# A change to a kernel

A Trainium2 kernel in raw Bass. Each change is traced through the code before it is run; then its result is given, and at the end why.

## The inputs

From the reference program:

~~~python
D_MODEL = 1024
BATCH = 1
SEQ = 512
DEPTH = 1
MLA_HEADS = 4
QK_NOPE = 128
QK_ROPE = 64
V_HEAD = 128
Q_LORA = 256
KV_LORA = 256
QK_HEAD = QK_NOPE + QK_ROPE
MLA_WIDTH = MLA_HEADS * V_HEAD
HG_HEADS = 4
HG_DK = 128
HG_DV = 128
HG_FDIM = HG_HEADS * HG_DK
HG_WIDTH = HG_HEADS * HG_DV
CHUNK = 64
D_MIX = MLA_WIDTH + HG_WIDTH
D_FF = -(-8 * D_MODEL // (3 * 256)) * 256
PLE_DIM = 256
ROPE_THETA = 10000.0
EPS = 1e-6
Q_BLOCK = 128
IN_SIZES = (Q_LORA, KV_LORA, QK_ROPE, HG_FDIM, HG_FDIM, HG_FDIM, HG_WIDTH, HG_WIDTH)
D_IN = sum(IN_SIZES)
IN_SPLITS = tuple(int(v) for v in np.cumsum(IN_SIZES)[:-1])
CHUNK_2 = 128
RET_HEADS = 4
RET_DK = 128
RET_DV = 256
RET_QK_W = RET_HEADS * RET_DK
RET_V_W = RET_HEADS * RET_DV
SGU_GROUPS = 4
SGU_W = 1024
SGU_GW = SGU_W // SGU_GROUPS
D_FF_2 = 2816
CONV_W = 3
ROPE_BASE = 10000.0
IN_SPLITS_2 = (RET_QK_W, RET_QK_W, RET_V_W, RET_V_W, SGU_W, SGU_W, D_MODEL, D_MODEL)
IN_W = sum(IN_SPLITS_2)
_drawn_inputs = setup_inputs
def setup_inputs(seed=0):
    out = dict(first_inputs(seed))
    for name, value in second_inputs(seed + 1).items():
        if name != "x":
            out[name + "_2"] = value
    return out
def setup_inputs(seed=0):
    import zlib
    import numpy as np
    out = dict(_drawn_inputs(seed))
    spreads = {}
    factors = {'g_qa': 8.0,
     'g_kva': 7.536,
     'g_qn': 8.0,
     'g_kn': 8.0,
     'lb_param': 64.0,
     'g_ple': 200.0,
     'sgu_ln_b_2': 141.113,
     'b_spatial_2': 138.977,
     'conv_b_2': 48.056,
     'g_hgo': 8.0,
     'g_ffn': 6.804,
     'g_pre_mix_2': 12.14,
     'sgu_ln_g_2': 53.878,
     'g_post_mix_2': 35.559,
     'g_pre_ffn_2': 18.945,
     'g_post_ffn_2': 39.094,
     'w_ple_gate': 3.7,
     'ret_decay_logit_2': 8.0}
    for name, (base, spread) in spreads.items():
        noise = np.random.default_rng([zlib.crc32(name.encode()), seed]).standard_normal(out[name].shape)
        drawn = base * np.exp(spread * noise) if base else spread * noise
        out[name] = __import__('jax').numpy.asarray(drawn.astype(out[name].dtype))
    for name, factor in factors.items():
        out[name] = (out[name] * factor).astype(out[name].dtype)
    return out
~~~

## The kernel

This version passes the check below. Parts that the changes do not touch are left out, as marked.

~~~python
import numpy as np
import concourse.bass as bass
from concourse import mybir
F32, F32R, I32 = mybir.dt.float32, mybir.dt.float32r, mybir.dt.int32
ALU, ACT, AX = mybir.AluOpType, mybir.ActivationFunctionType, mybir.AxisListType
COMPUTE = (mybir.EngineType.PE, mybir.EngineType.Activation, mybir.EngineType.DVE)
SP_ONLY = (mybir.EngineType.SP,)
P = 128
S = 512
D = 1024
KT = D // P
TT = S // P
EPS = 1e-6
HEADS = 4
NOPE, ROPE, VH = 128, 64, 128
QK = NOPE + ROPE
LORA = 256
HG_CHUNK = 64
NCH = S // HG_CHUNK
# ... lines 20 to 63 left out
    after = np.maximum(n - m, 0)
    before = np.maximum(m - n, 0)
# ... lines 66 to 74 left out
class Mark:
    def __init__(self, sem, base, i=None, step=0):
        self.sem, self.base, self.i, self.step = sem, base, i, step
    def value(self):
        return self.base if self.i is None else self.i * self.step + self.base
    def before(self):
        return Mark(self.sem, self.base - self.step, self.i, self.step)
    def last(self, rounds):
        return Mark(self.sem, self.base + (rounds - 1) * self.step)
class Queue:
    def __init__(self, nc, engine, name):
        self.nc, self.e, self.sem, self.count, self.i, self.step = nc, engine, nc.alloc_semaphore(name), 0, None, 0
        self.seen = {}
    def wait(self, *marks):
        for m in marks:
            if m is None:
                continue
            key = (m.sem.name, m.i is None)
# ... lines 93 to 95 left out
            self.e.wait_ge(m.sem, m.value())
    def done(self, ins):
        ins.then_inc(self.sem, 1)
        self.count += 1
        return Mark(self.sem, self.count, self.i, self.step)
    def do(self, fn, *args, after=(), **kw):
        self.wait(*after)
        return self.done(fn(*args, **kw))
    def now(self):
        return Mark(self.sem, self.count, self.i, self.step)
def program(nc, x, p, positions, g_mix, w_in, g_qa, g_kva, w_qb, w_kvb, g_qn, g_kn, lb_param, g_hgo, w_o,
# ... lines 107 to 112 left out
    T, A, V, G, SP = nc.tensor, nc.scalar, nc.vector, nc.gpsimd, nc.sync
# ... lines 114 to 118 left out
    def sb(name, shape, dt=F32, at=None):
        size = int(np.prod(shape[1:])) * 4
        if at is None:
            at = top[0]
            top[0] += (size + 31) // 32 * 32
            assert not limit or top[0] <= limit[0]
        return nc.alloc_sbuf_tensor_at(name, shape, dtype=dt, offset=at)
    xT = sb("residual", [P, KT, S])
    raw = [sb(f"slab_raw{j}", [P, SLAB]) for j in range(2)]
    w_hi = [sb(f"slab_hi{j}", [P, SLAB], F32R) for j in range(2)]
    w_lo = [sb(f"slab_lo{j}", [P, SLAB], F32R) for j in range(2)]
    h_base = top[0]
    h_hi = sb("h_hi", [P, KT, S], F32R)
    h_lo = sb("h_lo", [P, KT, S], F32R)
    cs = sb("const_small_sb", [P, 2 * P + 12])
    ident, ones, ccol = cs[:, 0:P], cs[:, P:2 * P], cs[:, 2 * P:]
    eps_col, halfpi_col, freq_col, sign_col = (ccol[:, k:k + 1] for k in range(4))
    cols = sb("param_cols", [P, 3 * P])
    dcol = sb("decay_cols", [P, 8 * 10])
    rcol = sb("rstd_cols", [P, 32])
    xcol = sb("x_rstd_cols", [P, TT])
    xrow = sb("x_rstd_rows", [P, S])
    NT = 8
    tmp = [sb(f"tmp{j}", [P, S]) for j in range(NT)]
    tmp_end = top[0]
    arena = top[0] + 2048
    limit.append(arena)
    BLK = S * 4
    assert arena + 44 * BLK <= nc.sbuf_usable_end, (arena, nc.sbuf_usable_end)
    def slot(name, first, n, dt=F32, shape=None):
        assert first + n <= 44
        return sb(name, shape or [P, n, S], dt, at=arena + first * BLK)
# ... lines 151 to 153 left out
    bank = [nc.alloc_psum_tensor(f"bank{b}", [P, S], F32) for b in range(8)]
# ... lines 155 to 165 left out
    landed = [nc.alloc_semaphore(f"slab_landed{j}") for j in range(2)]
    s_hi = nc.alloc_semaphore("slab_hi_done")
    s_lo = nc.alloc_semaphore("slab_lo_done")
    s_tile = nc.alloc_semaphore("slab_products")
    s_evac = [nc.alloc_semaphore(f"bank_read{b}") for b in range(4)]
# ... lines 171 to 176 left out
    def load_slab(columns, *srcs, i=None, per_round=2):
# ... lines 178 to 182 left out
        k = srcs[0].shape[1]
        dst = raw[g % 2][:, 0:k * columns].rearrange("p (k c) -> p k c", k=k)
        at = 0
        for src in srcs:
            n = int(np.prod(src.shape[2:]))
            SP.dma_start(dst[:, :, at:at + n] if len(srcs) > 1 else dst, src).then_inc(landed[g % 2], 16)
            landings[g % 2] += 16
            at += n
        landing[g] = landings[g % 2]
    def load_loop(rounds, *sources):
        first = stream["loaded"]
        with nc.Fori(0, rounds, engines=SP_ONLY) as i:
            for src in sources:
                load_slab(SLAB // src(i).shape[1], src(i), i=i, per_round=len(sources))
# ... lines 197 to 202 left out
    def split_slab(slabs_per_round=2):
# ... lines 204 to 206 left out
        if g >= 2:
            A.wait_ge(s_tile, at_round(2 * (g - 1), 2 * slabs_per_round))
        A.activation(w_hi[g % 2][:, :], raw[g % 2][:, :], ACT.Copy).then_inc(s_hi, 1)
        V.wait_ge(s_hi, at_round(g + 1, slabs_per_round))
        V.tensor_tensor(w_lo[g % 2][:, :], raw[g % 2][:, :], w_hi[g % 2][:, :].bitcast(F32),
                        ALU.subtract).then_inc(s_lo, 1)
    def slab_parts(slabs_per_round=2):
        g = stream["used"]
        stream["used"] += 1
        T.wait_ge(s_lo, at_round(g + 1, slabs_per_round))
        return g, w_hi[g % 2], w_lo[g % 2]
    def three(psum, a_hi, a_lo, b_hi, b_lo, start, stop, skip=False):
        T.matmul(psum, a_hi, b_hi, start=start, stop=False, skip_group_check=skip)
        T.matmul(psum, a_hi, b_lo, start=False, stop=False, skip_group_check=skip)
        return T.matmul(psum, a_lo, b_hi, start=False, stop=stop, skip_group_check=skip)
    def use_bank(b):
        if loop["i"] is None:
            pe.wait(*free[b])
        if uses[b]:
            T.wait_ge(s_evac[b], at_round(uses[b], 1))
        uses[b] += 1
    class Product:
        def __init__(self, b, ready):
            self.b, self.ready, self.ps = b, ready, bank[b]
        def wait(self, *qs):
            for q in qs:
                q.e.wait_ge(s_tile, self.ready)
    def products_fm(src_hi=None, src_lo=None, per=2, ready=None):
# ... lines 235 to 240 left out
        def product(k, t):
            ins = three(bank[banks[t]][:, :], hv[:, k, t * P:(t + 1) * P], lv[:, k, t * P:(t + 1) * P],
                        src_hi[:, k, :], src_lo[:, k, :], k == 0, k == KT - 1)
            if k == KT - 1:
                ins.then_inc(s_tile, 1)
# ... lines 246 to 255 left out
    def products_tm(per=2):
# ... lines 257 to 259 left out
        for t in range(2):
# ... lines 261 to 267 left out
            last.then_inc(s_tile, 1)
# ... lines 269 to 273 left out
    class Loop:
        def __init__(self, n, slabs=2, bank_uses=1, **counts):
            self.n, self.slabs, self.bank_uses, self.counts = n, slabs, bank_uses, counts
        def __enter__(self):
# ... lines 278 to 284 left out
            self.base = [q.count for q in queues]
# ... lines 286 to 289 left out
        def __exit__(self, *e):
            if e[0] is None:
# ... lines 292 to 299 left out
                for q, k, b0 in zip(queues, ("pe", "act", "dve", "pool"), self.base):
                    said[k] = q.count - b0
                wrong = {k: v for k, v in said.items() if v != self.counts.get(k, 0)}
                assert not wrong, said
                for q, b0 in zip(queues, self.base):
                    q.count = b0 + (q.count - b0) * self.n
# ... lines 306 to 308 left out
    def dma(dst, src, sem, e=G):
        return e.dma_start(dst, src).then_inc(sem, 16)
# ... lines 311 to 314 left out
    def sum_rows(dst, sq, ready, first, last, clear, which=None):
        pe.wait(*ready)
        for t in range(TT):
            ins = T.matmul(dst[:, t:t + 1], sq[:, t * P:(t + 1) * P], which or ones[:, 0:1], start=clear and t == 0,
                           stop=last, skip_group_check=True)
        return pe.done(ins)
    def rstd_cols(dst, sums, n, ready):
        m = act.do(A.activation, dst, sums, ACT.Sqrt, bias=eps_col, scale=1.0 / n, after=ready)
        return dve.do(V.reciprocal, dst, dst, after=(m,)), m
    def spread(b, rcols, dtile, ready, busy=()):
# ... lines 325 to 328 left out
        return pe.do(T.matmul, bank[b][:, :], ones, dtile, start=True, stop=True, after=(m,))
    def sum_tiles(marks, first=0):
        m = marks[0]
        for k in range(1, len(marks)):
            m = dve.do(V.tensor_tensor, tmp[first][:, :], tmp[first][:, :], tmp[first + k][:, :], ALU.add,
                       after=(m, marks[k]))
        return m
    class Norm:
# ... lines 337 to 343 left out
        def tile(self, k, ready):
            m = act.do(A.activation, h_hi[:, k, :], xT[:, k, :], ACT.Identity, scale=col(self.gname, k),
                       after=(*(self.busy if k == 0 else ()), ready))
            self.parts.append(dve.do(V.scalar_tensor_tensor, h_lo[:, k, :], xT[:, k, :], col(self.gname, k),
                                     h_hi[:, k, :].bitcast(F32), ALU.mult, ALU.subtract, after=(m,)))
# ... lines 349 to 369 left out
    def scaled_tm(prod, dst, tok, fn):
        prod.wait(act)
        src = prod.ps[:, :].rearrange("p (u c) -> p u c", u=2)
        A.activation(dst[:, 0, :], src[:, 0, :], fn, scale=xcol[:, tok:tok + 1])
        return read_last(prod, A.activation, dst[:, 1, :], src[:, 1, :], fn, scale=xcol[:, tok + 1:tok + 2])
# ... lines 375 to 378 left out
    def ago(q, k):
        return None if q.i is None else Mark(q.sem, q.count + k - q.step, q.i, q.step)
# ... lines 381 to 384 left out
    def split_tile(t_ap, ready, hi_ap, lo_ap, busy=()):
        am = act.do(A.activation, hi_ap, t_ap, ACT.Copy, after=(*ready, *busy))
        return dve.do(V.tensor_tensor, lo_ap, t_ap, hi_ap.bitcast(F32), ALU.subtract, after=(am,))
    d_const, d_rows, d_rows_a, d_x = (
        nc.alloc_semaphore(n) for n in ("consts_landed", "rows_landed", "rows_landed_from_act", "x_landed"))
    c1 = slot("const_mix1_sb", 43, 1, shape=[P, 3 * P + P])
    perm, maskf, maskb = c1[:, 0:P], c1[:, P:2 * P], c1[:, 2 * P:3 * P]
    x_tm = slot("x_tm", 0, 8, shape=[P, TT, D])
    rows = slot("param_rows", 8, 1, shape=[P, 3, P])
    rows_zero = dve.do(V.memset, rows[:, :, :], 0.0)
    dma(cs[:, :], const_small, d_const, SP)
    for t in range(TT):
        dma(x_tm[:, t, :], x[0, t * P:(t + 1) * P, :], d_x, SP)
    load_slab(CW, weight_cols(w_in, 0))
    G.wait_ge(dve.sem, rows_zero.base)
    A.wait_ge(dve.sem, rows_zero.base)
    row_loads = [0, 0]
    def load_rows(dst, src):
        k = int(row_loads[0] > row_loads[1])
        dma(dst, src, (d_rows, d_rows_a)[k], (G, A)[k])
        row_loads[k] += 1
    for name, ap in (("g_mix", g_mix), ("g_qa", g_qa), ("g_kva", g_kva), ("g_qn", g_qn[:, 0:NOPE]),
# ... lines 407 to 409 left out
        load_rows(rows[r:r + src.shape[0], 0, :], src)
    for name, src in (("g_hgo", g_hgo.rearrange("a h d -> (a h) d")),
# ... lines 412 to 416 left out
        load_rows(rows[r:r + src.shape[0], 0, :], src)
# ... lines 418 to 438 left out
    load_slab(HEADS * QK, *[qb_cols[:, :, hd, 0:NOPE] for hd in range(HEADS)],
              *[qb_cols[:, :, hd, NOPE:QK] for hd in range(HEADS)])
    load_slab(CW, weight_cols(w_in, z0 + 7 * CW))
    load_slab(HEADS * 2 * P, w_kvb.rearrange("(k p) c -> p k c", p=P))
# ... lines 443 to 459 left out
    T.wait_ge(d_const, 16)
    A.wait_ge(d_const, 16)
    V.wait_ge(d_const, 16)
    T.wait_ge(d_x, 16 * TT)
    x_ready = []
    for k in range(KT):
        b = take((4, 5, 6, 7))
        for t in range(TT):
            m = T.transpose(bank[b][:, t * P:(t + 1) * P], x_tm[:, t, k * P:(k + 1) * P], ident)
        m = pe.done(m)
# ... lines 470 to 475 left out
    T.wait_ge(d_rows, 16 * row_loads[0])
    T.wait_ge(d_rows_a, 16 * row_loads[1])
    b = take()
    for blk in range(3):
        m = T.transpose(bank[b][:, blk * P:(blk + 1) * P], rows[:, blk, :], ident)
    cols_ready = dve.do(V.tensor_copy, cols[:, :], bank[b][:, 0:3 * P], after=(pe.done(m),))
# ... lines 482 to 484 left out
    d_c1 = nc.alloc_semaphore("mix1_consts_landed")
    G.wait_ge(pe.sem, pe.count)
    dma(c1[:, 0:3 * P], const_mix1[:, 0:3 * P], d_c1)
    zt = slot("z", 0, 20)
    v_hg = zt[:, 12:16, :]
    c_raw = slot("c_raw", 20, 4)
    cq_hi, cq_lo, ckv_hi, ckv_lo = (slot(n, 32 + 2 * k, 2, F32R)
# ... lines 492 to 494 left out
    kr_raw = slot("kr_raw", 24, 1)
# ... lines 496 to 509 left out
    last.then_inc(s_tile, 2)
    V.wait_ge(s_tile, 2 * g + 2)
# ... lines 512 to 516 left out
        read = sum_rows(bank[b][:, TT * j:TT * (j + 1)], tmp[2 * j][:, :], (sum_tiles(m[2 * j:2 * j + 2], 2 * j),),
                        True, True, j == 0)
    r, m = rstd_cols(rcol[:, 0:2 * TT], bank[b][:, 0:2 * TT], LORA, (read,))
    free[b] = (m,)
    c_parts = []
    for j, gname in enumerate(("g_qa", "g_kva")):
        b = take()
        rr = spread(b, rcol[:, TT * j:TT * (j + 1)], tmp[2 * j + 1], (r,))
        for k in range(2):
            kk = 2 * j + k
            hm = dve.do(V.scalar_tensor_tensor, tmp[4 + kk][:, :], c_raw[:, kk, :], col(gname, k), bank[b][:, :],
# ... lines 528 to 533 stand in the diff
    m = dve.do(V.tensor_tensor, lower, L0, L1, ALU.max, after=(cols_ready,))
    a0 = dve.do(V.tensor_tensor, e0, L0, lower, ALU.subtract, after=(m,))
    a1 = dve.do(V.tensor_tensor, e1, L1, lower, ALU.subtract, after=(m,))
    m0 = act.do(A.activation, e0, e0, ACT.Exp, after=(a0,))
    m1 = act.do(A.activation, e1, e1, ACT.Exp, after=(a1,))
    m = dve.do(V.tensor_tensor, e1, e0, e1, ALU.add, after=(m0, m1))
    m = dve.do(V.reciprocal, e1, e1, after=(m,))
    m = dve.do(V.tensor_tensor, lower, e0, e1, ALU.mult, after=(m,))
    low_ready = dve.do(V.tensor_scalar, one_minus, lower, -1.0, 1.0, ALU.mult, ALU.add, after=(m,))
    with Loop(3) as i:
        for s2 in range(2):
            split_slab()
            tiles = products_fm()
            for t in range(2):
                scaled(tiles[t], tile_at(zt, i, 4, 2 * s2 + t))
    z_ready = evac_marks()
    tiles = products_tm()
# ... lines 551 to 578 stand in the diff
        b = take((4, 5, 6))
        m = pe.do(T.matmul, bank[b][:, :], perm, t, start=True, stop=True, after=ready)
        sw = dve.do(V.tensor_tensor, tmp[tb][:, :], bank[b][:, :], sin1, ALU.mult, after=(m, tables))
        free[b] = (sw,)
        m = dve.do(V.tensor_tensor, t, t, cos1, ALU.mult, after=(m, sw))
        return dve.do(V.tensor_tensor, t, t, tmp[tb][:, :], ALU.add, after=(m, sw))
    def hi_out(tiles, s2):
        for t in range(2):
            scaled_tm(tiles[t], v_hg[:, 2 * t:2 * t + 2, s2 * CW:(s2 + 1) * CW], 2 * t, ACT.Identity)
    for k in range(HEADS):
        hq_ready = act.do(A.activation, zt[:, k, :], zt[:, k, :], ACT.Silu, after=z_ready)
# ... lines 590 to 605 left out
    kr_sq = squares(kr_raw[:, 0, :], z_ready + [m2], [(HEADS + hd, lower_half, True, False) for hd in range(HEADS)])
# ... lines 607 to 609 left out
    hv, lv = (w[:, 0:2 * HEADS * QK].rearrange("p (k c) -> p k c", k=2) for w in (hi, lo))
    pe.wait(c_parts[1])
    q_ready = []
    for t in range(6):
# ... lines 614 to 617 left out
        if t in (2, 5):
            m.then_inc(s_tile, 1)
            m = Mark(s_tile, 2 * g + 1 + (t == 5))
        else:
            m = pe.done(m)
        dst = q_nope[:, t, :] if t < HEADS else q_rope[:, t - HEADS, :]
        e = dve.do(V.tensor_copy, dst, bank[b][:, :], after=(m,))
        jobs = ([(t, all_rows, True, False)] if t < HEADS else
                [(2 * (t - HEADS), lower_half, False, True), (2 * (t - HEADS) + 1, upper_half, False, True)])
# ... lines 627 to 632 left out
    for k in range(8):
        f = zt[:, 4 + k, :]
        m = act.do(A.activation, f, f, ACT.Sigmoid)
        f_ready.append(dve.do(V.tensor_scalar, f, f, one_minus[:, k:k + 1], lower[:, k:k + 1], ALU.mult, ALU.add,
# ... lines 637 to 641 left out
    hv, lv = (w[:, :].rearrange("p (k h c) -> p k h c", k=2, h=HEADS) for w in (hi, lo))
    pe.wait(c_parts[3])
    k_ready, v_ready = [], []
    for t in range(HEADS):
# ... lines 646 to 649 left out
        m = pe.done(m)
        e = dve.do(V.tensor_copy, k_nope[:, t, :], bank[b][:, :], after=(m,))
        squares(k_nope[:, t, :], (e,), [(HEADS + t, all_rows, False, True)])
# ... lines 653 to 655 left out
    for t in range(TT):
        b = take((4, 5, 6))
        tok = slice(t * P, (t + 1) * P)
        for k in range(2):
            m = three(bank[b][:, :].rearrange("p (h c) -> p h c", h=HEADS), ckv_hi[:, k, tok], ckv_lo[:, k, tok],
                      hv[:, k, :, P:2 * P], lv[:, k, :, P:2 * P], k == 0, k == 1)
        if t in (1, 3):
            m.then_inc(s_tile, 1)
            m = Mark(s_tile, 2 * g + 1 + (t == 3))
        else:
            m = pe.done(m)
# ... lines 667 to 670 left out
        e = act.do(A.activation, v_mla[:, t, :], bank[b][:, :], ACT.Copy, after=(m, Mark(s_tile, 2 * g)))
# ... lines 672 to 674 left out
    order = [n for hd in range(HEADS) for n in (hd, HEADS + hd)]
    def head_rows(at):
        n = order[at]
        b = row_bank[n] = 4 + at % 4
        claim(b)
        dt = tmp[at % 4]
        dt_free[n] = spread(b, rcol[:, TT * n:TT * (n + 1)], dt, (r_all, *((dt_free[order[at - 4]],) if at >= 4 else ())))
    def head_scaled(n):
        hd, is_k = n % HEADS, n >= HEADS
# ... lines 684 to 686 left out
        m1 = dve.do(V.scalar_tensor_tensor, t, t, col("g_kn" if is_k else "g_qn"), bank[b][:, :], ALU.mult, ALU.mult,
                    after=(rr, (k_ready if is_k else q_ready)[hd]))
        if is_k:
            m2 = dve.do(V.tensor_tensor, k_rope[half, hd // 2, :], kr_raw[half, 0, :], bank[b][half, :], ALU.mult,
                        after=(rr, KR))
        else:
            t = q_rope[half, hd // 2, :]
            m2 = dve.do(V.scalar_tensor_tensor, t, t, col("g_qn_rope")[half, :], bank[b][half, :], ALU.mult, ALU.mult,
                        after=(rr, q_ready[HEADS + hd // 2]))
        free[b] = (m1, m2)
        head_ready[n] = (m1, m2)
# ... lines 698 to 702 left out
    for at in range(4):
        head_rows(at)
# ... lines 705 to 707 left out
    h_read = Mark(s_tile, 2 * stream["used"])
    for at in range(4):
        head_scaled(order[at])
    pair_rotated(0)
    for at in range(4, 8):
        head_rows(at)
# ... lines 714 to 716 left out
    for at in range(4, 8):
        head_scaled(order[at])
    pair_rotated(1)
    log_f = [sb(f"log_f{k}", [P, S], at=h_base + (4 + k + 4 * (k // 4)) * BLK)[:, :] for k in range(8)]
    lf_ready = [act.do(A.activation, log_f[k], zt[:, 4 + k, :], ACT.Ln, after=(f_ready[k], h_read)) for k in range(8)]
    for k in range(HEADS):
        hg_done = act.do(A.activation, zt[:, 16 + k, :], zt[:, 16 + k, :], ACT.Silu, after=hg_ready)
    reset = slot("reset", 24, 1)[:, 0, :]
    d_reset = nc.alloc_semaphore("reset_landed")
    G.wait_ge(dve.sem, dve.count)
    dma(reset, const_mix1[:, 3 * P:3 * P + S], d_reset)
    p_t = slot("weights_t", 36, 4)
    scale = QK ** -0.5
    mcol = sb("softmax_cols", [P, 2, 4])
    pv_done, exp_read, copied = None, {}, {}
    units = [(hd, j) for hd in range(HEADS) for j in range(TT)]
    score, attn_ready = {}, []
    def scores(u):
        hd, j = units[u]
        b = 4 + u % 2
        claim(b)
        qt = slice(j * P, (j + 1) * P)
        half = slice(ROPE * (hd % 2), ROPE * (hd % 2 + 1))
        pe.wait(*head_ready[hd], *head_ready[HEADS + hd])
        T.matmul(bank[b][:, :], q_nope[:, hd, qt], k_nope[:, hd, :], start=True, stop=False)
        m = pe.done(T.matmul(bank[b][:, :], q_rope[half, hd // 2, qt], k_rope[half, hd // 2, :], start=False, stop=True))
        c = mcol[:, u % 2, :]
        m = dve.do(V.reduce_max, c[:, 0:1], bank[b][:, :], AX.X, after=(m,))
        m = dve.do(V.tensor_scalar, c[:, 1:2], c[:, 0:1], -scale, None, ALU.mult, after=(m,))
        w = tmp[u % 2]
        m = act.do(A.activation, w[:, :], bank[b][:, :], ACT.Exp, bias=c[:, 1:2], scale=scale, accum_out=c[:, 2:3],
                   after=(m, exp_read.get(u - 2)))
        free[b] = (m,)
        score[u] = m
# ... lines 751 to 754 left out
    def transposed(u):
# ... lines 756 to 759 left out
        for kb in range(TT):
            m = T.transpose(bank[b][:, kb * P:(kb + 1) * P], tmp[u % 2][:, kb * P:(kb + 1) * P], ident)
        m = exp_read[u] = pe.done(m)
# ... lines 763 to 766 left out
    def values(hd):
# ... lines 768 to 770 left out
        for kb in range(TT):
            m = T.matmul(bank[b][:, :], v_mla[:, kb, hd * VH:(hd + 1) * VH], p_t[:, kb, :], start=kb == 0,
                         stop=kb == TT - 1)
        m = pe.done(m)
        am = act.do(A.activation, h_hi[:, hd, :], bank[b][:, :], ACT.Copy, after=(m,))
        e = dve.do(V.tensor_tensor, h_lo[:, hd, :], bank[b][:, :], h_hi[:, hd, :].bitcast(F32), ALU.subtract, after=(am,))
# ... lines 777 to 780 left out
    a_t = slot("gla_scores", 31, 1)[:, 0, :]
    kd_t = slot("gla_keys_t", 42, 1)[:, 0, :].rearrange("p (j d) -> p j d", j=TT)
    st = sb("gla_states", [P, NCH, P], at=tmp_end - 2 * BLK)
    decs = sb("gla_decay", [P, 2, NCH])
# ... lines 785 to 790 left out
    def prepare(n):
# ... lines 792 to 795 left out
        if back:
            m = dve.do(V.tensor_tensor_scan, bb[:, ::-1], reset, bb[:, ::-1], 0.0, ALU.mult, ALU.add,
                       after=(lf_ready[k],))
        else:
            m = dve.do(V.tensor_tensor_scan, bb, reset, bb, 0.0, ALU.mult, ALU.add, after=(lf_ready[k],))
        at = lambda x: chunks(bb)[:, :, x:x + 1].broadcast_to([P, NCH, HG_CHUNK])
        m_mid = dve.do(V.tensor_tensor, chunks(ki), chunks(bb), at(mid), ALU.subtract, after=(m, *scores_read))
        m_last = dve.do(V.tensor_tensor, chunks(kd), at(last), chunks(bb), ALU.subtract, after=(m,))
        m_k = act.do(A.activation, f, f, ACT.Identity, scale=-1.0, bias=ccol[:, 4:5])
        e1 = act.do(A.activation, qi, ki, ACT.Exp, after=(m_mid, *scores_read))
        e2 = act.do(A.activation, ki, ki, ACT.Exp, scale=-1.0, after=(e1,))
# ... lines 807 to 811 left out
    def decayed(n):
# ... lines 813 to 815 left out
        m1 = dve.do(V.tensor_tensor, qi, qi, q, ALU.mult, after=(e1, hq_ready))
        m3 = dve.do(V.tensor_tensor, kd, kd, k, ALU.mult, after=(e3, m_k))
        m2 = dve.do(V.tensor_tensor, k, ki, k, ALU.mult, after=(e2, m3))
        m4 = dve.do(V.tensor_tensor, qb, qb, q, ALU.mult, after=(e4,))
        stage[n] = (m2, m3, m4, e5)
    def intra(n):
        m2, m3, m4, e5 = stage[n]
        k = zt[:, 4 + 4 * (n % 2) + n // 2, :]
        claim(6)
        pe.wait(m2)
        for j in range(TT):
            sl = slice(j * P, (j + 1) * P)
            m = T.matmul(bank[6][:, sl], k[:, sl], qi[:, sl], start=j == 0, stop=True, skip_group_check=True)
        m = pe.done(m)
# ... lines 830 to 836 left out
        for j in range(TT):
            m = T.transpose(bank[2][:, j * P:(j + 1) * P], kd[:, j * P:(j + 1) * P], ident)
        m = pe.done(m)
# ... lines 840 to 844 left out
    def state(n):
# ... lines 846 to 853 left out
        for half in range(2):
            rws = slice(HG_CHUNK * half, HG_CHUNK * (half + 1))
            first = True
            for c in (c for c in range(NCH) if c % 2 == half and c in order):
                j = c // 2
                m = T.matmul(bank[bs[half]][:, j * P:(j + 1) * P], kd_t[rws, j, :], v_hg[rws, j, cols_v],
                             start=first, stop=True, skip_group_check=True)
                first = False
        m = kv_done = pe.done(m)
        prev = None
        for c in order:
# ... lines 865 to 868 left out
            else:
                prev = dve.do(V.scalar_tensor_tensor, st[:, to, :], st[:, c, :], decs[:, n % 2, c:c + 1], kv,
                              ALU.mult, ALU.add, after=(prev, e5))
# ... lines 872 to 875 left out
    def outputs(n):
# ... lines 877 to 883 left out
        for j in range(TT):
            sl = slice(j * P, (j + 1) * P)
            m = T.matmul(bank[7][:, sl], v_hg[:, j, cols_v], a_t[:, sl], start=not back and j == 0, stop=False,
                         skip_group_check=True)
        for c in range(NCH):
# ... lines 889 to 891 left out
            m = T.matmul(bank[7][:, sl], st[:, c, :], qb[:, sl], start=False, stop=True, skip_group_check=True)
        read = pe.done(m)
# ... lines 894 to 903 left out
        m = sum_rows(bank[3][:, 0:TT], zt[:, 8 + hd, :], (norm_stage[hd],), True, True, True)
        r, m = rstd_cols(rcol[:, TT * hd:TT * (hd + 1)], bank[3][:, 0:TT], P, (m,))
        free[3] = (m,)
        norm_stage[hd] = r
    def head_output(hd):
        claim(3)
        r = spread(3, rcol[:, TT * hd:TT * (hd + 1)], zt[:, 8 + hd, :], (norm_stage[hd],))
        o = zt[:, 4 + hd, :]
        m = dve.do(V.scalar_tensor_tensor, o, o, col("g_hgo", hd), bank[3][:, :], ALU.mult, ALU.mult, after=(r,))
        free[3] = (m,)
        m = dve.do(V.tensor_tensor, o, o, zt[:, 16 + hd, :], ALU.mult, after=(m, hg_done))
# ... lines 915 to 925 stand in the diff
        weights(2 * n)
        if prev_head is not None:
            head_squares(prev_head)
        if n:
            transposed(2 * n - 1)
        kv_read = state(n)
        scores(2 * n + 1)
        if n < 2 * HEADS - 1:
            decayed(n + 1)
        weights(2 * n + 1)
        if prev_head is not None:
            head_sums(prev_head)
# ... lines 938 to 943 stand in the diff
    head_squares(HEADS - 1)
    head_sums(HEADS - 1)
    transposed(2 * n + 1)
    values(HEADS - 1)
    head_output(HEADS - 1)
    mix_ready = attn_ready + [mix_ready[HEADS + hd] for hd in range(HEADS)]
    x_marks = []
    with Loop(2) as i:
        for s2 in range(2):
            split_slab()
            tiles = products_fm(ready=mix_ready if s2 == 0 else None)
            for t in range(2):
                tiles[t].wait(dve)
                xt = tile_at(xT, i, 4, 2 * s2 + t)
                x_marks.append(read_last(tiles[t], V.tensor_tensor, xt, xt, tiles[t].ps[:, :], ALU.add))
    x_marks = [Mark(m.sem, m.base + r * m.step) for r in range(2) for m in x_marks]
    norm = Norm("g_ffn", x_marks, (Mark(s_tile, 2 * stream["used"]), dve.now()))
    hid_hi, hid_lo = slot("hid_hi", 0, FT, F32R), slot("hid_lo", FT, FT, F32R)
    def swiglu(i, r0, norm):
        for s2 in range(2):
            split_slab()
            tiles = first_products(norm) if norm and s2 == 0 else products_fm()
            for t in range(2):
# ... lines 967 to 978 left out
                dve.do(V.tensor_tensor, tile_at(hid_lo, i, 2, 2 * r0 + t), h_t, hh, ALU.subtract, after=(am,))
    rounds(FT // 2, swiglu, norm, act=4, dve=4)
    def down(hid_hi, hid_lo, more, last_round):
        whole = dve.now()
        pe.wait(Mark(dve.sem, dve.count - last_round))
# ... lines 984 to 986 left out
        def products(first_tile, start, stop, per=2):
            g, hi, lo = slab_parts(per)
            hv, lv = (w[:, :].rearrange("p (k c) -> p k c", k=2) for w in (hi, lo))
            for n in range(KT):
# ... lines 991 to 993 left out
                if n % 4 == 3:
                    last.then_inc(s_tile, 1)
            return g
        split_slab()
        products(lambda t, k: t[:, k, :], True, False)
        rounds = FT // 4 - 1
        with Loop(rounds, bank_uses=0) as i:
            for s2 in range(2):
                split_slab()
                products(lambda t, k: tile_at(t, i, 4, 2 + 2 * s2 + k), False, False)
        for s2 in range(2):
            if more or s2 == 0:
                split_slab()
            if s2 == 1:
# ... lines 1008 to 1013 stand in the diff
        if n < 4:
            V.wait_ge(done[n].sem, done[n].base)
            V.tensor_tensor(xT[:, n, :], xT[:, n, :], bank[n][:, :], ALU.add).then_inc(s_evac[n], 1)
            x_ready.append(Mark(s_evac[n], uses[n]))
        else:
# ... lines 1019 to 1030 stand in the diff
        b = take()
        for t in range(TT):
            m = T.transpose(bank[b][:, t * P:(t + 1) * P], p_tm[:, t, k * P:(k + 1) * P], ident)
        m = pe.done(m)
        am = act.do(A.activation, p_hi[:, k, :], bank[b][:, :], ACT.Copy, after=(m,))
        e = dve.do(V.tensor_tensor, p_lo[:, k, :], bank[b][:, :], p_hi[:, k, :].bitcast(F32), ALU.subtract, after=(am,))
        free[b] = (e,)
        p_parts.append(e)
    split_slab()
    g, hi, lo = slab_parts()
    hv, lv = (w[:, :].rearrange("p (k c) -> p k c", k=2) for w in (hi, lo))
    pe.wait(*p_parts)
    proj_ready = []
    for n in range(KT):
# ... lines 1045 to 1048 left out
        if n % 4 == 3:
            m.then_inc(s_tile, 1)
            m = Mark(s_tile, 2 * g + 1 + n // 4)
        else:
            m = pe.done(m)
# ... lines 1054 to 1058 left out
    def gated_embedding(i, r0, norm):
        for s2 in range(2):
            split_slab()
            tiles = first_products(norm) if norm and s2 == 0 else products_fm()
            for t in range(2):
# ... lines 1064 to 1066 left out
                m = scaled(tiles[t], gt)
                m = act.do(A.activation, gt, gt, ACT.Sigmoid, after=(m,))
                m = dve.do(V.tensor_tensor, gt, gt, tile_at(proj, i, 4, 4 * r0 + n), ALU.mult, after=(m,))
                xt = tile_at(xT, i, 4, 4 * r0 + n)
                x_marks.append(dve.do(V.tensor_tensor, xt, xt, gt, ALU.add, after=(m,)))
    x_marks = []
    rounds(2, gated_embedding, norm, act=4, dve=8)
    qk, v_ret, gate = slot("ret_qk", 0, 8), slot("ret_v", 8, 8, shape=[P, TT, SGU_W]), slot("ret_gate", 16, 8)
    c2 = slot("const_mix2_sb", 24, 3)
    after_t, before_t, xif_t, xib_t = (c2[:, 0, k * P:(k + 1) * P] for k in range(4))
    cos2, sin2 = c2[:, 1, :], c2[:, 2, :]
    y_hi, y_lo = slot("y_hi", 28, 8, F32R), slot("y_lo", 36, 8, F32R)
    d_c2 = nc.alloc_semaphore("mix2_consts_landed")
    d_logit = nc.alloc_semaphore("decay_logits_landed")
    dma(c2[:, :, :], const_mix2.rearrange("p (k s) -> p k s", k=3), d_c2)
    logit, lg, e8, z8, zz8, q8, dec, zeta, neg8 = (dcol[:, 8 * k:8 * (k + 1)] for k in range(9))
    dma(logit, ret_decay_logit_2.rearrange("d h -> (d h)").partition_broadcast(P), d_logit)
    x_marks = [Mark(m.sem, m.base) for m in x_marks]
    norm = Norm("g_pre_mix_2", x_marks, (Mark(s_tile, 2 * stream["used"]), dve.now()))
    V.wait_ge(d_c2, 16)
    def rotated(i, r0, norm):
        for s2 in range(2):
            split_slab()
            tiles = first_products(norm) if norm and s2 == 0 else products_fm()
            if norm and s2 == 0:
                dve.do(V.tensor_tensor, cos2, cos2, xrow[:, :], ALU.mult)
                dve.wait(dve.do(V.tensor_tensor, sin2, sin2, xrow[:, :], ALU.mult))
            for t in range(2):
# ... lines 1095 to 1100 left out
                m1 = read_last(tiles[t], V.tensor_tensor, dst, ps[:, :], cos2, ALU.mult)
                m2 = dve.do(V.tensor_tensor, sw[:, :], sw[:, :], sin2, ALU.mult)
                dve.do(V.tensor_tensor, dst, dst, sw[:, :], ALU.add, after=(m1, m2))
# ... lines 1104 to 1107 left out
    m = act.do(A.activation, e8, logit, ACT.Abs)
    m = act.do(A.activation, e8, e8, ACT.Exp, scale=-1.0, after=(m,))
    m = dve.do(V.tensor_scalar, z8, e8, 2.0, None, ALU.add, after=(m,))
# ... lines 1111 to 1114 left out
    for n in range(15, 1, -2):
        m = dve.do(V.scalar_tensor_tensor, q8, q8, 1 / n, zz8, ALU.add, ALU.mult, after=(m,))
    m = dve.do(V.scalar_tensor_tensor, q8, q8, 1.0, z8, ALU.add, ALU.mult, after=(m,))
    m0 = dve.do(V.tensor_scalar, neg8, logit, 0.0, None, ALU.min)
    lg_ready = dve.do(V.scalar_tensor_tensor, lg, q8, -2.0, neg8, ALU.mult, ALU.add, after=(m, m0))
    dmat, xi_f, xi_b = slot("ret_dmat", 27, 1), slot("ret_xi_f", 25, 1), slot("ret_xi_b", 26, 1)
    K_SCALE = RDK ** -0.5
    for hd in range(HEADS):
        hc = slice(hd * P, (hd + 1) * P)
        m = dve.do(V.tensor_scalar, dmat[:, 0, hc], after_t, lg[:, hd:hd + 1], None, ALU.mult, after=(lg_ready,))
        m = dve.do(V.scalar_tensor_tensor, dmat[:, 0, hc], before_t, lg[:, 4 + hd:5 + hd], dmat[:, 0, hc], ALU.mult,
                   ALU.add, after=(m,))
        act.do(A.activation, xi_f[:, 0, hc], xif_t, ACT.Exp, scale=lg[:, hd:hd + 1], after=(lg_ready, qk_ready))
        me = act.do(A.activation, xi_b[:, 0, hc], xib_t, ACT.Exp, scale=lg[:, 4 + hd:5 + hd])
# ... lines 1129 to 1131 left out
    act.do(A.activation, zeta, zeta, ACT.Exp, after=(mz0, mz1))
    me = act.do(A.activation, dec, lg, ACT.Exp, scale=float(P))
    for t in (dmat, xi_f, xi_b):
        tables = dve.do(V.tensor_scalar, t[:, 0, :], t[:, 0, :], K_SCALE, None, ALU.mult, after=(me,))
    w_sp = slot("w_spatial_raw", 24, 1)[:, 0, :].rearrange("p (g q) -> p g q", g=GRP)
    d_sp = nc.alloc_semaphore("spatial_landed")
    G.wait_ge(tables.sem, tables.base)
    dma(w_sp, w_spatial_2.rearrange("g p q -> p g q"), d_sp)
# ... lines 1140 to 1155 left out
    r_f, r_b = (slot(n, at, 2, shape=[P, TT, RDV]) for n, at in (("ret_state_f", 34), ("ret_state_b", 42)))
    ln_stats, ln_mv, ln_rs = sb("ln_stats", [P, 8, 6]), sb("ln_mean_var", [P, 8, 2]), sb("ln_rstd", [P, 8])
# ... lines 1158 to 1163 left out
    def ret_prepare(hd):
        q, k = qk[:, hd, :], qk[:, HEADS + hd, :]
# ... lines 1166 to 1168 left out
        for j in range(RC):
            T.matmul(bank[0][:, chunk[j]], k[:, chunk[j]], q[:, chunk[j]], start=j == 0, stop=True,
                     skip_group_check=True)
        claim(1)
        for j in range(RC):
            m = T.transpose(bank[1][:, chunk[j]], k[:, chunk[j]], ident)
        m = pe.done(m)
        m1 = act.do(A.activation, kf, bank[1][:, :], ACT.Identity, scale=zeta[:, hd:hd + 1], after=(m, kv_read))
        m2 = act.do(A.activation, kb, bank[1][:, :], ACT.Identity, scale=zeta[:, 4 + hd:5 + hd])
        free[1] = (m2,)
        sm = dve.do(V.tensor_tensor, per_chunk(k), per_chunk(bank[0][:, :]), table(dmat, hd), ALU.mult,
                    after=(m, tables))
# ... lines 1181 to 1185 left out
        keys_t[hd] = (m1, m2)
    def ret_pairs(hd):
# ... lines 1188 to 1192 left out
        for n, (src, j) in enumerate(((kf, 0), (kf, 1), (kf, 2), (kb, 3), (kb, 2), (kb, 1))):
            m = T.matmul(bank[2 + n // 2][:, (n % 2) * RDV:(n % 2 + 1) * RDV], src[:, chunk[j]], v_ret[:, j, vc],
                         start=n % 2 == 0, stop=True, skip_group_check=True)
        pair_t[hd] = pe.done(m)
        return pair_t[hd]
    def ret_states(hd):
        for d, r in ((0, r_f), (1, r_b)):
            for j in range(RC - 1):
# ... lines 1201 to 1204 left out
                else:
                    m = dve.do(V.scalar_tensor_tensor, r[:, j, :], r[:, j - 1, :], dec[:, 4 * d + hd:4 * d + hd + 1],
                               kv, ALU.mult, ALU.add, after=(m,))
        st_ready[hd] = m
        free[2] = free[3] = free[4] = (m,)
    def ret_outputs(hd):
# ... lines 1211 to 1214 left out
        for j in range(RC):
            c = slice(j * P, (j + 1) * P)
            terms = [(qk[:, HEADS + hd, c], v_ret[:, j, vc])]
# ... lines 1218 to 1222 left out
            for n, (a, b) in enumerate(terms):
                m = T.matmul(o, a, b, start=n == 0, stop=n == len(terms) - 1)
        out_done[hd] = pe.done(m)
    def ret_layernorm(hd):
        base = 4 * (hd % 2)
        for j in range(RC):
            o = bank[5 + j // 2][:, (j % 2) * RDV:(j % 2 + 1) * RDV]
            m = dve.do(V.bn_stats, ln_stats[:, base + j, :], o, after=(out_done[hd],))
            mm = dve.do(V.bn_aggr, ln_mv[:, base + j, :], ln_stats[:, base + j, :], after=(m,))
        rs = ln_rs[:, base:base + 4]
        m = act.do(A.activation, rs, ln_mv[:, base:base + 4, 1:2].rearrange("p j a -> p (j a)"), ACT.Sqrt, bias=eps_col,
                   scale=1.0, after=(mm,))
        m = dve.do(V.reciprocal, rs, rs, after=(m,))
        for j in range(RC):
            o = bank[5 + j // 2][:, (j % 2) * RDV:(j % 2 + 1) * RDV]
            dst = tmp[4 + 2 * (hd % 2) + j // 2][:, (j % 2) * RDV:(j % 2 + 1) * RDV]
            mm = dve.do(V.tensor_scalar, dst, o, ln_mv[:, base + j, 0:1], rs[:, j:j + 1], ALU.subtract, ALU.mult,
# ... lines 1240 to 1242 left out
    def ret_gated(hd):
        pe.wait(ln_ready[hd])
        for e in range(2):
            claim(7)
            for j in range(RC):
                src = tmp[4 + 2 * (hd % 2) + j // 2][:, (j % 2) * RDV + e * P:(j % 2) * RDV + (e + 1) * P]
                m = T.transpose(bank[7][:, j * P:(j + 1) * P], src, ident)
            m = o_read[hd] = pe.done(m)
# ... lines 1251 to 1255 left out
    for step in range(HEADS + 2):
        if step < HEADS:
            ret_prepare(step)
        if 1 <= step <= HEADS:
            ret_outputs(step - 1)
        if step < HEADS:
            kv_read = ret_pairs(step)
            ret_states(step)
        if 1 <= step <= HEADS:
# ... lines 1265 to 1269 left out
    bs_b = slot("b_spatial_rows", 26, 1)
    d_bs = nc.alloc_semaphore("b_spatial_landed")
    G.wait_ge(dve.sem, dve.count)
    dma(bs_b[:, 0, :], b_spatial_2.rearrange("g p -> (g p)").partition_broadcast(P), d_bs)
    sv_stats = sb("sv_stats", [P, TT, 4, 6])
# ... lines 1275 to 1286 left out
    m = act.do(A.activation, ln_rs[:, 0:TT], ln_mv[:, 0:TT, 1:2].rearrange("p j a -> p (j a)"), ACT.Sqrt, bias=eps_col,
               scale=1.0, after=(m,))
    m = dve.do(V.reciprocal, ln_rs[:, 0:TT], ln_rs[:, 0:TT], after=(m,))
    for t in range(TT):
        xhat_ready = dve.do(V.tensor_scalar, v_ret[:, t, :], v_ret[:, t, :], ln_mv[:, t, 0:1], ln_rs[:, t:t + 1],
                            ALU.subtract, ALU.mult, after=(m,))
    merged = slot("merged", 0, 8)
    def gated_branch(add, y_ready):
        ops = 2 if add else 1
        act.wait(dve.now())
        with Loop(4, act=2, dve=2 * ops) as i:
# ... lines 1298 to 1306 left out
            for t in range(2):
# ... lines 1308 to 1311 left out
                if add:
                    m = dve.do(V.tensor_tensor, tmp[4 + t][:, :], tmp[4 + t][:, :], tmp[2 + t][:, :], ALU.mult,
                               after=(copied[t], am))
                    dve.do(V.tensor_tensor, dst, dst, tmp[4 + t][:, :], ALU.add, after=(m,))
# ... lines 1316 to 1318 left out
    w_t, w_rows, mixed = slot("w_spatial_t", 25, 1)[:, 0, :], slot("w_spatial_rowsums", 27, 1)[:, 0, :], slot("mixed", 16, 8)
    T.wait_ge(d_sp, 16)
    V.wait_ge(d_bs, 16)
    b = take()
    for g in range(GRP):
        m = T.transpose(bank[b][:, g * P:(g + 1) * P], w_sp[:, g, :], ident)
    wt_ready = dve.do(V.tensor_copy, w_t, bank[b][:, :], after=(pe.done(m),))
    free[b] = (wt_ready,)
    b = take()
    m = pe.do(T.matmul, bank[b][:, :], ones, w_t, start=True, stop=True, after=(wt_ready,))
# ... lines 1329 to 1332 left out
    for c in range(KT):
        b = take()
        grp = slice(P * (c // 2), P * (c // 2 + 1))
        for j in range(RC):
            m = T.matmul(bank[b][:, j * P:(j + 1) * P], v_ret[:, j, c * P:(c + 1) * P], w_t[:, grp],
                         start=j == 0, stop=True, skip_group_check=True)
        m = pe.done(m)
        off = tmp[c % 2][:, 0:P]
        m1 = dve.do(V.scalar_tensor_tensor, off, w_rows[:, grp], col("sgu_ln_b_2", c), bs_b[:, 0, grp], ALU.mult, ALU.add,
                    after=(rows_ready, mix_read.get(c - 2)))
        mix_read[c] = dve.do(V.scalar_tensor_tensor, per_chunk(mixed[:, c, :]), per_chunk(bank[b][:, :]),
                             col("sgu_ln_g_2", c), off.unsqueeze(1).broadcast_to([P, RC, P]), ALU.mult, ALU.add,
                             after=(m, m1))
# ... lines 1346 to 1348 left out
    with Loop(2, act=8, dve=8) as i:
        for s2 in range(2):
            split_slab()
            tiles = products_fm()
            for t in range(2):
# ... lines 1354 to 1359 left out
                y_parts.append(dve.do(V.tensor_tensor, tile_at(y_lo, i, 4, n), w, tile_at(y_hi, i, 4, n).bitcast(F32),
                                      ALU.subtract, after=(am,)))
    y_parts = [Mark(m.sem, m.base + r * m.step) for r in range(2) for m in y_parts]
# ... lines 1363 to 1365 left out
    o2 = slot("mixed_out", 8, 8)
# ... lines 1367 to 1379 left out
    o_marks = [Mark(m.sem, m.base + r * m.step) for r in range(2) for m in o_marks]
    def add_normed(src, ready, gname, busy, norm=None, banks=(4, 5, 6, 7)):
# ... lines 1382 to 1394 left out
        def scale_add(k):
# ... lines 1396 to 1399 left out
            made.append(dve.do(V.tensor_tensor, xT[:, k, :], xT[:, k, :], t[:, :], ALU.add, after=(m,)))
# ... lines 1401 to 1406 left out
    norm = Norm("g_pre_ffn_2", busy=(Mark(s_tile, 2 * stream["used"]),))
# ... lines 1408 to 1410 left out
    hid_hi, hid_lo = slot("hid2_hi", 0, FT, F32R), slot("hid2_lo", FT, FT, F32R)
    def col_at(name, i, off):
        return cols[:, bass.ds(i * 2 + ROWS[name] + off, 1)]
    def conv_mlp(i, r0, norm):
        for s2 in range(2):
# ... lines 1416 to 1421 left out
            am = [act.do(A.activation, acc[t], hid[t], ACT.Identity, scale=col_at("conv_w1", i, f[t]),
                         bias=col_at("conv_b_2", i, f[t]), after=(m[t], ago(dve, 8 if s2 else 10)))
                  for t in range(2)]
            m = [dve.do(V.scalar_tensor_tensor, acc[t][:, 1:S], hid[t][:, 0:S - 1], col_at("conv_w0", i, f[t]),
                        acc[t][:, 1:S], ALU.mult, ALU.add, after=(am[t],)) for t in range(2)]
            m = [dve.do(V.scalar_tensor_tensor, acc[t][:, 0:S - 1], hid[t][:, 1:S], col_at("conv_w2", i, f[t]),
                        acc[t][:, 0:S - 1], ALU.mult, ALU.add, after=(m[t],)) for t in range(2)]
# ... lines 1429 to 1434 left out
            for t in range(2):
                dve.do(V.tensor_tensor, tile_at(hid_lo, i, 2, 2 * r0 + t), acc[t], his[t].bitcast(F32), ALU.subtract,
                       after=(am[t],))
    rounds(FT // 2, conv_mlp, norm, act=8, dve=12)
    done = down(hid_hi, hid_lo, False, 12)
    o3 = slot("mlp_out", 0, 2)
    o3_ready = {}
    for n in (6, 7):
        o3_ready[n] = dve.do(V.tensor_copy, o3[:, n - 6, :], bank[n][:, :], after=(done[n],))
        free[n] = (o3_ready[n],)
    x_ready = add_normed([bank[n][:, :] for n in range(6)] + [o3[:, n, :] for n in range(2)],
                         [done[n] if n < 6 else o3_ready[n] for n in range(KT)], "g_post_ffn_2", (), None, (6, 7))
# ... lines 1447 to 1451 left out
    out_tm = slot("out_tm", 8, 8)
    stored = nc.alloc_semaphore("out_stored")
    for half in range(2):
# ... lines 1455 to 1457 left out
        for k in range(4):
            pe.wait(x_ready[4 * half + k])
            for t in range(TT):
                m = T.transpose(bank[banks[t]][:, k * P:(k + 1) * P], xT[:, 4 * half + k, t * P:(t + 1) * P], ident)
        m = pe.done(m)
        for t in range(TT):
# ... lines 1464 to 1468 left out
            SP.wait_ge(e.sem, e.base)
            SP.dma_start(out[0, t * P:(t + 1) * P, half * 4 * P:(half + 1) * 4 * P], out_tm[:, n, :]).then_inc(stored, 16)
    SP.wait_ge(stored, 16 * 2 * TT)
_INS = ["x", "p", "positions", "g_mix", "w_in", "g_qa", "g_kva", "w_qb", "w_kvb", "g_qn", "g_kn", "lb_param",
# ... lines 1473 to 1476 left out
def kernel(**inputs):
# ... lines 1478 to 1480 left out
    arrays = {n: np.ascontiguousarray(inputs[n]) for n in _INS}
    arrays.update(const_tables())
    args = {n: nc.dram_tensor(f"in_{n}", a.shape, mybir.dt.from_np(a.dtype), kind="ExternalInput").ap()
            for n, a in arrays.items()}
    out = nc.dram_tensor("out", (1, S, D), F32, kind="ExternalOutput").ap()
# ... lines 1486 to 1488 left out
~~~

## The check

Each version is built for the chip and then run in the instruction-level simulator with its race detector on. The run must end, and the outputs must be finite and agree with the reference within bounds. A version can fail by a data race, a semaphore race, a deadlock, NaN or inf, wrong values, a read of memory that it has not written, or a refusal by the build. The simulator fills memory that was never written with NaN and refuses most reads of bytes that still belong to an earlier tile. The race detector takes semaphore waits and drains, with what follows from them, as order. Queue order serves between TensorE's matmuls and transposes, except in the row-tile case below; on another engine it does not order a compute instruction's write after an earlier compute instruction's read, whatever the distance. It also counts as data races, when nothing orders them, two engines on one PSUM bank and 32-partition quadrant, reads included; two matmuls from different row tiles of one tiling mode into one bank and quadrant; and two Pool instructions in which different Q7 cores both read or both write the same 16 partitions, the cores being counted from each operand's start partition. A wait on an engine's compute instruction covers its earlier compute instructions. Most reads of SBUF or PSUM bytes last written under another tensor's name are refused, padding included.

## Change 1, to the kernel above

~~~diff
--- before.py
+++ after.py
@@ -528,6 +528,28 @@
                         ALU.mult, ALU.mult, after=(rr,))
             c_parts.append(split_tile(tmp[4 + kk][:, :], (hm,), c_hi[kk], c_lo[kk]))
         free[b] = (hm,)
+    cos1, sin1 = slot("rope_cos", 42, 1)[:, 0, :], slot("rope_sin", 31, 1)[:, 0, :]
+    pos_i = sb("pos_i", [P, S], I32, at=arena + 31 * BLK)
+    d_pos = nc.alloc_semaphore("positions_landed")
+    dma(pos_i[:, :], positions[0].partition_broadcast(P), d_pos)
+    V.wait_ge(d_pos, 16)
+    C1, C2 = 6.28125, float(np.float32(2 * np.pi - 6.28125) // 2.0 ** -23 * 2.0 ** -23)
+    C3 = float(2 * np.pi - C1 - C2)
+    MAGIC = 1.5 * 2.0 ** 23
+    PI = 3.1415925
+    m = dve.do(V.tensor_copy, tmp[0][:, :], pos_i[:, :], after=(c_parts[-1],))
+    m = dve.do(V.tensor_scalar, tmp[0][:, :], tmp[0][:, :], freq_col, None, ALU.mult, after=(m,))
+    m = dve.do(V.tensor_scalar, tmp[1][:, :], tmp[0][:, :], float(1 / (2 * np.pi)), MAGIC, ALU.mult, ALU.add, after=(m,))
+    m = dve.do(V.tensor_scalar, tmp[1][:, :], tmp[1][:, :], MAGIC, None, ALU.subtract, after=(m,))
+    for c in (C1, C2, C3):
+        m = dve.do(V.scalar_tensor_tensor, tmp[0][:, :], tmp[1][:, :], -c, tmp[0][:, :], ALU.mult, ALU.add, after=(m,))
+    m = dve.do(V.tensor_scalar, tmp[0][:, :], tmp[0][:, :], -PI, PI, ALU.max, ALU.min, after=(m,))
+    m1 = act.do(A.activation, tmp[1][:, :], tmp[0][:, :], ACT.Abs, after=(m,))
+    m1 = act.do(A.activation, cos1, tmp[1][:, :], ACT.Sin, bias=halfpi_col, scale=-1.0, after=(m1,))
+    m2 = act.do(A.activation, tmp[1][:, :], tmp[0][:, :], ACT.Sin, after=(m1,))
+    tables = dve.do(V.tensor_scalar, sin1, tmp[1][:, :], sign_col, None, ALU.mult, after=(m1, m2))
+    V.wait_ge(d_c1, 16)
+    T.wait_ge(d_c1, 16)
     lbc = sb("lower_bounds", [P, 4, 8])
     L0, L1 = (cols[:, ROWS["lb_param"] + 8 * k:ROWS["lb_param"] + 8 * (k + 1)] for k in range(2))
     lower, one_minus, e0, e1 = (lbc[:, k, :] for k in range(4))
@@ -551,28 +573,6 @@
     q_nope, q_rope = slot("q_nope", 25, 4), slot("q_rope", 29, 2)
     k_nope, k_rope = slot("k_nope", 20, 4), slot("k_rope", 40, 2)
     v_mla = slot("v_mla", 32, 4)
-    cos1, sin1 = slot("rope_cos", 42, 1)[:, 0, :], slot("rope_sin", 31, 1)[:, 0, :]
-    pos_i = sb("pos_i", [P, S], I32, at=arena + 31 * BLK)
-    d_pos = nc.alloc_semaphore("positions_landed")
-    dma(pos_i[:, :], positions[0].partition_broadcast(P), d_pos)
-    V.wait_ge(d_pos, 16)
-    C1, C2 = 6.28125, float(np.float32(2 * np.pi - 6.28125) // 2.0 ** -23 * 2.0 ** -23)
-    C3 = float(2 * np.pi - C1 - C2)
-    MAGIC = 1.5 * 2.0 ** 23
-    PI = 3.1415925
-    m = dve.do(V.tensor_copy, tmp[0][:, :], pos_i[:, :], after=(c_parts[-1],))
-    m = dve.do(V.tensor_scalar, tmp[0][:, :], tmp[0][:, :], freq_col, None, ALU.mult, after=(m,))
-    m = dve.do(V.tensor_scalar, tmp[1][:, :], tmp[0][:, :], float(1 / (2 * np.pi)), MAGIC, ALU.mult, ALU.add, after=(m,))
-    m = dve.do(V.tensor_scalar, tmp[1][:, :], tmp[1][:, :], MAGIC, None, ALU.subtract, after=(m,))
-    for c in (C1, C2, C3):
-        m = dve.do(V.scalar_tensor_tensor, tmp[0][:, :], tmp[1][:, :], -c, tmp[0][:, :], ALU.mult, ALU.add, after=(m,))
-    m = dve.do(V.tensor_scalar, tmp[0][:, :], tmp[0][:, :], -PI, PI, ALU.max, ALU.min, after=(m,))
-    m1 = act.do(A.activation, tmp[1][:, :], tmp[0][:, :], ACT.Abs, after=(m,))
-    m1 = act.do(A.activation, cos1, tmp[1][:, :], ACT.Sin, bias=halfpi_col, scale=-1.0, after=(m1,))
-    m2 = act.do(A.activation, tmp[1][:, :], tmp[0][:, :], ACT.Sin, after=(m1,))
-    tables = dve.do(V.tensor_scalar, sin1, tmp[1][:, :], sign_col, None, ALU.mult, after=(m1, m2))
-    V.wait_ge(d_c1, 16)
-    T.wait_ge(d_c1, 16)
     def rotate(t, ready, gcol, tb, g_done=False):
         if gcol is not None:
             ready = (dve.do(V.tensor_scalar, t, t, gcol, None, ALU.mult, after=ready),)
@@ -915,11 +915,11 @@
         mix_ready[HEADS + hd] = split_tile(o, (m,), h_hi[:, HEADS + hd, :], h_lo[:, HEADS + hd, :], lf_read)
     pe.wait(*z_all)
     lf_read = []
+    scores(0)
     prepare(0)
     decayed(0)
     for n in range(2 * HEADS):
         prev_head = n // 2 - 1 if n >= 2 and n % 2 == 0 else None
-        scores(2 * n)
         intra(n)
         if n < 2 * HEADS - 1:
             prepare(n + 1)
@@ -938,6 +938,8 @@
         if n and n % 2 == 0:
             pv_done = values(n // 2 - 1)
         transposed(2 * n)
+        if n < 2 * HEADS - 1:
+            scores(2 * n + 2)
         out_read = outputs(n)
         if prev_head is not None:
             head_output(prev_head)
@@ -1008,6 +1010,10 @@
                 pe.wait(whole)
             g = products(lambda t, k: t[:, FT - 4 + 2 * s2 + k, :], False, s2 == 1)
         return [Mark(s_tile, 2 * g + 1 + n // 4) for n in range(KT)]
+    p_tm = sb("p_tm", [P, TT, 2 * P], at=tmp_end - 2 * BLK)
+    d_p = nc.alloc_semaphore("p_landed")
+    G.wait_ge(dve.sem, dve.count)
+    dma(p_tm[:, :, :], p[0, 0].rearrange("(t q) c -> q t c", q=P), d_p)
     done = down(hid_hi, hid_lo, True, 4)
     x_ready = []
     for n in range(KT):
@@ -1019,12 +1025,8 @@
             m = dve.do(V.tensor_tensor, xT[:, n, :], xT[:, n, :], bank[n][:, :], ALU.add, after=(done[n],))
             free[n] = (m,)
             x_ready.append(m)
-    p_tm = slot("p_tm", 0, 2, shape=[P, TT, 2 * P])
     p_hi, p_lo = slot("p_hi", 2, 2, F32R), slot("p_lo", 4, 2, F32R)
     proj = slot("ple_proj", 8, KT)
-    d_p = nc.alloc_semaphore("p_landed")
-    G.wait_ge(s_tile, done[-1].base)
-    dma(p_tm[:, :, :], p[0, 0].rearrange("(t q) c -> q t c", q=P), d_p)
     T.wait_ge(d_p, 16)
     p_parts = []
     for k in range(2):
~~~

### Trace

1. Hunks in order.
   - Hunk 1/2: the rotary tables move ahead of `Loop(3)`. They touch `pos_i` and `sin1` (slot 31), `cos1` (slot 42), tmp[0], tmp[1], `d_pos`, and the V and T waits on `d_c1`.
   - Hunk 3: `scores(0)` goes before `prepare(0)`, and `scores(2n+2)` follows `transposed(2n)`. It touches banks 4/5, tmp[0] and `mcol`.
   - Hunk 4/5: `p_tm` moves from slots 0-1 to `tmp_end - 2 * BLK`. Its DMA is issued before `down`, behind `G.wait_ge(dve.sem, dve.count)`. The line `G.wait_ge(s_tile, done[-1].base)` is removed.

2. Is anything live in slots 31 and 42 when the tables are made early? Printed owners are z 0-19, c_raw 20-23, kr_raw 24, the c splits 32-39 and c1 43. `q_rope` is 29-30 and `k_rope` 40-41. Neither slot is hit. `pos_i` is read by the first tensor_copy, and `sin1` overwrites it only after the DVE/ACT chain. tmp[0] and tmp[1] are written after `c_parts[-1]`, whose DVE predecessors waited for the spreads that read tmp[1]. The tables depend on `d_pos` and the constants only. G's preceding wait is on PE work already issued, so no cycle forms.

3. Does `Loop(3)` count the moved operations? They lie outside the loop, whose counts start from `self.base` taken on entry. Its asserted counts are unchanged.

4. Scores by hand.
   - Start: scores(0) writes bank 4, then tmp[0]. Its Exp waits for the DVE max chain, which waits for PE, so earlier DVE and PE uses of tmp[0] are covered.
   - n=0: weights(0), scores(1), weights(1), transposed(0), scores(2). The Exp of scores(2) waits for `exp_read[0]`, set by transposed(0) just before.
   - n=3: transposed(6) precedes scores(8).
   - n=6: scores(14). n=7: the guard skips 16 and scores(15) is the last of 16 units.
   - `mcol[:, 0, :]` is rewritten after a PE mark that follows transposed(2n) in PE order. The body of `transposed` that waits for weights is partly left out.

5. Does `outputs(n)` touch tmp[0], now live across it? Its printed lines use bank 7, `v_hg`, `a_t`, `st` and `qb`; the evacuation lines are left out, so nothing is claimed there. The WAR cover that scores(2n) gave after outputs(n-1) is also given by intra(n), whose PE mark comes after outputs(n-1).

6. `p_tm` placement: 4*256*4 = 4096 bytes equals two BLK of 2048, so it covers exactly tmp[6] and tmp[7]. The last swiglu DVE subtract waits for `am`, so waiting for the full DVE count also covers ACT. `down` uses no tmp in its printed lines. The transposes wait for `d_p` at 16, and their evacuations wait for PE before tmp is reused. This access holds.

7. What else hung on the removed wait? FT = 2816/128 = 22, so `hid_hi` is slots 0-21 and `hid_lo` slots 22-43. `down` reads all of both on PE. `p_hi` and `p_lo` (slots 2-5) are written after a PE mark later than `down`'s matmuls, which is ordered.

8. Next transfers on G: after `rounds(2, gated_embedding, ...)` comes `c2 = slot("const_mix2_sb", 24, 3)` and then `dma(c2[:, :, :], ..., d_c2)`, with default engine G. The printed lines from `rounds` to this DMA hold no G wait. Slots 24-26 are `hid_lo` tiles 2, 3 and 4. Before the change, G had waited for `done[-1]`, the last down product, so the c2 write came after those reads. After it, the last G wait printed is for the DVE count at the end of swiglu, before any down product.

9. Can another construct hold G back? `COMPUTE` lists PE, Activation and DVE, and `load_loop` uses `SP_ONLY`; slab loads go on SP. Some lines of the ple section are left out (1045-1048, 1054-1058, 1064-1066), but nothing printed gives G a wait there. The p DMA's completion is waited for by T, not by G. A DMA waits on no semaphore itself; only its issuing sequencer does, as the Trainium skill's DMA page states.

10. Timing by hand: the DVE count is reached, G issues p and then c2 at once. PE is then at slab 0 of `down`, tiles 0 and 1. The Loop's first trip reads tiles 2-5 through `2 + 2 * s2 + k`, including `hid_lo[:, 2..4, :]` at slots 24-26. The c2 write has no order with these matmuls. It probably lands before some of them, so the values would be spoiled and the bytes would carry another tensor's name.

11. Weighing: the table move, the scores pipeline and `p_tm` itself close on printed waits. The unguarded c2 DMA against PE's `hid_lo` reads is unordered on every schedule. The forecast is a data race in SBUF; a refused read of renamed bytes is the same fault's other possible face.

Verdict before the run: it fails with a data race (chance of passing: 6 in 100).

### Result

The version failed with a data race.

~~~text
RaceCondition: Single-core race (core 0)
READ(hid_lo_3123) without proper synchronization with prior op WRITE(const_mix2_sb_4401) that updates mix2_consts_landed to 16, but this READ only waited on mix2_consts_landed >= 0. The prior op is SDMA packets on SWDGE queue 0 (qPoolDynamic) engines 0,1,2,3,4,5,6,7,8,9,10,11,12,13,14,15 (#16 on engine 0).
Prior Instruction I-4404 :  PL DMACopy out=[dt.float32@const_mix2_sb_4401_set:[[1536, 128], [1, 1536]]] in=[dt.float32@in_const_mix2_set:[[1536, 128], [1, 1536]]] queue=qPoolDynamic mode=Copy oob_is_err=True cce_op=AluOpType.bypass single_packet=False ant_dge_precooked=False  update:S[mix2_consts_landed]+=16
Current Instruction I-3642 :  PE Matmult out=[dt.float32@bank0_set:[[512, 128], [1, 512]]] in=[dt.float32r@hid_lo_3123_set:R[PE_tmp_3640][[11264, 128], [1, 512]], dt.float32r@slab_hi0_52_set:[[2048, 128], [1, 128]]] start_tensor_calc=False stop_tensor_calc=False tile_size=(128, 128) tile_position=(0, 0) 
~~~

## Trying a fix

Steps 8 and 10 found it: I-4404 writes `const_mix2_sb` (slots 24-26) while I-3642, a product of `down`, reads `hid_lo` there. The removed `G.wait_ge(s_tile, done[-1].base)` was the guard. G needs it after the early p transfer, before c2; its old place serves.

~~~diff
--- before.py
+++ after.py
@@ -1028,4 +1028,5 @@
     p_hi, p_lo = slot("p_hi", 2, 2, F32R), slot("p_lo", 4, 2, F32R)
     proj = slot("ple_proj", 8, KT)
+    G.wait_ge(s_tile, done[-1].base)
     T.wait_ge(d_p, 16)
     p_parts = []
~~~

G issues the p transfer early as before, then holds at the last product of `down`, so the c2 write follows every `hid_lo` read. PE needs nothing from G beyond `d_p`, whose transfer is already issued, so no cycle arises, and no count or space changes. The remaining risk is a hidden clash of `p_tm` with tmp[6] or tmp[7] in left-out lines of the later gated stage; the printed waits make that unlikely. Chance of passing: 90 in 100.

The patched version passed the check.

The run confirms that the wait, back on Pool behind the early `p_tm` copy, cures the fault; it was not run on a chip. It also clears the forecast's doubt about tmp[6] and tmp[7], as far as the check goes. Nothing the change set out to do is given up. The try's sentence that PE needs nothing from G beyond `d_p` is too broad: PE also waits for a later Pool copy, at `T.wait_ge(d_sp, 16)`, but only after the products that Pool waits for, so no cycle arises. By the printed lines, the wait would serve as well directly before `dma(c2[:, :, :], ..., d_c2)`. The table and scores hunks passed only together with the rest.

## Why change 1 failed

The deciding rule is from the Trainium skill's DMA page: only the issuing sequencer can hold a DMA back, by waiting before it issues. Before the change, Pool's wait for the last `down` product did that, and matmuls complete in program order, so it covered every earlier read. `d_c2` orders only the later table readers. A chip would be harmed too: the copy can replace hidden values before they are multiplied.

The trace in hindsight. Steps 8 to 10 decided it. Step 1 is false in its labels: "Hunk 3" for both scores moves and "Hunk 4/5" for `p_tm`. The diff has six hunks, so the scores moves are hunks 3 and 4 and `p_tm` is 5 and 6. Step 1 is also false in naming bank 5: the moved calls have even unit numbers, and `b = 4 + u % 2` gives them bank 4 alone. Steps 4, 5, 8 and 9 touched left-out lines; the message settles that no hidden Pool wait orders the c2 copy. The patched version keeps the table, scores and `p_tm` moves and passes, which settles those doubts for the check. No second fault was named.

To carry over. When a wait is removed from a queue, or replaced by a weaker one, list the later instructions on that queue, DMAs included, up to a wait that gives the same order, and check what each one reads or overwrites: the removed wait may have been their only guard.
